# A change to a kernel

A Trainium2 kernel in Tile. Each change is traced through the code before it is run; then its result is given, and at the end why.

## The inputs

From the reference program:

~~~python
D_MODEL = 1024
BATCH = 1
SEQ = 256
DEPTH = 2
N_MIXERS = 2
HEAD_DIM = 64
MEM_LEN = 256
MEM_HEADS = 4
MEM_WIDTH = MEM_HEADS * HEAD_DIM
MIX_WIDTH = D_MODEL - MEM_WIDTH
CONV_WIDTH = 31
MOBA_HEADS = MIX_WIDTH // HEAD_DIM
MOBA_BLOCK = 256
MOBA_TOPK = 3
Q_CHUNK = 64
N_GROUPS = 4
EXPERTS_PER_GROUP = 8
EXPERT_TOPK = 2
D_EXPERT = 512
LN_EPS = 1e-5
DEEPNORM_ALPHA = (2 * DEPTH) ** 0.25
DEEPNORM_BETA = (8 * DEPTH) ** -0.25
N_CONV_LAYERS = (DEPTH + 1) // 2
N_MOBA_LAYERS = DEPTH // 2
kernel_name = "hybrid_conformer_moba_memxattn_hmoe_deepnorm"
_drawn_inputs = setup_inputs
def setup_inputs(seed: int = 0) -> dict:
    key = jax.random.key(seed)
    ks = jax.random.split(key, 24)
    f32 = jnp.float32
    nrm = lambda k, shape, scale: jax.random.normal(k, shape, f32) * scale
    na, nb, L = N_CONV_LAYERS, N_MOBA_LAYERS, DEPTH
    G, E, F, D = N_GROUPS, EXPERTS_PER_GROUP, D_EXPERT, D_MODEL
    return {
        "x": nrm(ks[0], (BATCH, SEQ, D), 1.0),
        "mem": nrm(ks[1], (BATCH, MEM_LEN, D), 1.0),
        "w_mem_kv": nrm(ks[2], (D, 2 * MEM_WIDTH), D ** -0.5),
        "conv_w_in": nrm(ks[3], (na, D, 2 * MIX_WIDTH + MEM_WIDTH), D ** -0.5),
        "conv_dw_w": nrm(ks[4], (na, CONV_WIDTH, MIX_WIDTH), CONV_WIDTH ** -0.5),
        "conv_dw_b": nrm(ks[5], (na, MIX_WIDTH), 0.02),
        "conv_ln_g": 1.0 + nrm(ks[6], (na, MIX_WIDTH), 0.02),
        "conv_ln_b": nrm(ks[7], (na, MIX_WIDTH), 0.02),
        "moba_w_in": nrm(ks[8], (nb, D, 3 * MIX_WIDTH + MEM_WIDTH), D ** -0.5),
        "w_o": nrm(ks[9], (L, D, D), D ** -0.5 * DEEPNORM_BETA),
        "ln1_g": 1.0 + nrm(ks[10], (L, D), 0.02),
        "ln1_b": nrm(ks[11], (L, D), 0.02),
        "w_rg": nrm(ks[12], (L, D, G), D ** -0.5),
        "b_rg": nrm(ks[13], (L, G), 0.01),
        "w_re": nrm(ks[14], (L, D, G * E), D ** -0.5),
        "b_re": nrm(ks[15], (L, G * E), 0.01),
        "w_gate": nrm(ks[16], (L, G, E, D, F), D ** -0.5),
        "w_up": nrm(ks[17], (L, G, E, D, F), D ** -0.5),
        "w_down": nrm(ks[18], (L, G, E, F, D), F ** -0.5 * DEEPNORM_BETA),
        "ln2_g": 1.0 + nrm(ks[19], (L, D), 0.02),
        "ln2_b": nrm(ks[20], (L, D), 0.02),
    }
def setup_inputs(seed=0):
    import zlib
    import numpy as np
    out = dict(_drawn_inputs(seed))
    spreads = {}
    factors = {'conv_dw_b': 4.578, 'conv_ln_g': 8.0, 'conv_ln_b': 18.682, 'b_rg': 25.757, 'b_re': 8.0}
    for name, (base, spread) in spreads.items():
        noise = np.random.default_rng([zlib.crc32(name.encode()), seed]).standard_normal(out[name].shape)
        drawn = base * np.exp(spread * noise) if base else spread * noise
        out[name] = __import__('jax').numpy.asarray(drawn.astype(out[name].dtype))
    for name, factor in factors.items():
        out[name] = (out[name] * factor).astype(out[name].dtype)
    return out
~~~

## The kernel

This version passes the check below. Parts that the changes do not touch are left out, as marked.

~~~python
from contextlib import ExitStack
import concourse.bass as bass
import concourse.tile as tile
from concourse import mybir
from concourse._compat import with_exitstack
F32 = mybir.dt.float32
F32R = mybir.dt.float32r
BF = mybir.dt.bfloat16
I32 = mybir.dt.int32
U32 = mybir.dt.uint32
AF = mybir.ActivationFunctionType
OP = mybir.AluOpType
AX = mybir.AxisListType
PSUM = bass.MemoryType.PSUM
S = 256
D = 1024
NT = S // 128
J = D // 128
F = 512
HD = 64
P = 128
MIX = 768
MC = MIX // 128
CW = 31
NG = 4
EG = 8
NE = NG * EG
NL = 8 + NE
NSTAT = 4
NDYN = NE - NSTAT
STAT = slice(EG - 1, EG * NSTAT, EG)
NWIDE = 2
MAXOVER = 5
ALPHA = 4.0 ** 0.25
EPS = 1e-5
NEG = -1e30
FAR = 1e5
HW = 288
NB = 22
LATE = 1
NQ = 6
NV = 5
def _plan():
    h = lambda k: [("d", k, 128, 0)]
    d = lambda k: [("d", k, 64, 0), ("d", k + 1, 64, 64)]
    q = lambda k: [("d", k + i, 32, 32 * i) for i in range(4)]
    s = lambda k: [("s", k, 64, 0), ("s", k + 1, 64, 64)]
    return [s(0), s(2), q(16), h(0), d(2), h(1), d(4), q(20), d(6), d(8), d(10), d(12), d(14), q(24)]
class Blank:
    def __getattr__(self, name):
        return self
    def __call__(self, *args, **kwargs):
        return self
    __getitem__ = __gt__ = __call__
    def __enter__(self):
        return self
    def __exit__(self, *args):
        return None
def trunk(tc, *args):
    trace = body(Blank(), None, *[Blank() for _ in args])
    for i in range(len(trace) - 1, 0, -1):
        trace[i - 1] = min(trace[i - 1], trace[i])
    body(tc, trace, *args)
@with_exitstack
def body(ctx, tc, ahead, x, mem, w_mem_kv, conv_w_in, conv_dw_w, conv_dw_b, conv_ln_g, conv_ln_b,
          moba_w_in, w_o, ln1_g, ln1_b, w_rg, b_rg, w_re, b_re, w_gate, w_up, w_down,
          ln2_g, ln2_b, out):
    nc = tc.nc
    keep = ctx.enter_context(tc.tile_pool(name="keep", bufs=1))
    big = ctx.enter_context(tc.tile_pool(name="big", bufs=NB))
    wk = ctx.enter_context(tc.tile_pool(name="wk", bufs=1))
    ps = ctx.enter_context(tc.tile_pool(name="ps", bufs=4, space=PSUM))
    dr = ctx.enter_context(tc.tile_pool(name="dr", bufs=1, space=bass.MemoryType.DRAM))
    ctx.enter_context(tc.manual_schedule())
    def pa():
        return ps.tile([P, 512], F32, name="pa", tag="pa")
    def pb():
        return ps.tile([P, 512], F32, name="pb", tag="pb")
    def t1(name, dt=F32):
        return wk.tile([P, 256], dt, name=name, tag="t1", bufs=3)
    def t2(name, dt=F32):
        return wk.tile([P, 512], dt, name=name, tag="t2", bufs=3)
    def xt(shape, name):
        return wk.tile(shape, F32, name=name, tag="xg", bufs=1)
    def ot(shape, name):
        return wk.tile(shape, F32, name=name, tag="o", bufs=2)
    def small(shape, name, dt=F32, bufs=1):
        return wk.tile(shape, dt, name=name, tag=name, bufs=bufs)
    flip = [0]
    def evac(o, i):
        flip[0] ^= 1
        if flip[0]:
            nc.scalar.copy(o, i)
        else:
            nc.vector.tensor_copy(o, i)
    def rsqrt(o, v):
        nc.gpsimd.tensor_scalar(o, v, EPS, None, op0=OP.add)
        nc.gpsimd.tensor_tensor(o, o, mhalf[:, :o.shape[1]], op=OP.pow)
    use = {"a": 0, "done": 0, "loads": 0, "gates": [None]}
    todo, have, trace = [], {}, []
    def pump():
        while todo and ahead and use["loads"] < ahead[max(len(trace) - 1, 0)]:
            key, load, gate = todo[0]
            if gate not in use["gates"]:
                return
            todo.pop(0)
            use["loads"] += 1
            have[key] = load(big.tile([P, 2048], F32, name="w", tag="big"))
    def changed():
        trace.append(NB - use["a"] + use["done"])
        pump()
    def act(name, dt=F32):
        use["a"] += 1
        changed()
        return big.tile([P, 2048], dt, name=name, tag="big")
    def free(n=1):
        use["a"] -= n
        changed()
    def opened(gate):
        use["gates"].append(gate)
        pump()
    def want(key, load, gate=None):
        todo.append((key, load, gate))
    def held(key):
        return have[key] if ahead else tc
    def done(key):
        have.pop(key, None)
        use["done"] += 1
        changed()
    def view(ref, ap):
        return bass.AP(tensor=ref.tensor, offset=ref.offset, ap=ap) if ahead else ref
    def one(a, r):
        return a[bass.ds(r, 1)] if ahead else a
    def load_cols(src, c):
        def load(t_):
            o = t_.rearrange("p (j f) -> p j f", j=J)
            nc.sync.dma_start(o, src[:, c:c + 256].rearrange("(j p) f -> p j f", p=P))
            return t_
        return load
    def load_rows(src, r):
        def load(t_):
            nc.sync.dma_start(t_.rearrange("p (c d) -> p c d", c=2),
                              src[r:r + 256, :].rearrange("(c p) d -> p c d", p=P))
            return t_
        return load
    def load_gb(g, b):
        def load(t_):
            for i, r in enumerate((g, b)):
                nc.sync.dma_start(t_[:, i * D:(i + 1) * D],
                                  view(r, [[0, P], [1, D]]))
            return t_
        return load
    kvd = dr.tile([P, 1024], F32, name="kvd")
    def load_kv(t_):
        nc.sync.dma_start(t_[:, :1024], kvd)
        return t_
    wg_all = w_gate.rearrange("l g e d f -> (l g e) d f")
    wu_all = w_up.rearrange("l g e d f -> (l g e) d f")
    wd_all = w_down.rearrange("l g e f d -> (l g e) f d")
    def load_part(part, half, e):
        def load(t_):
            if part < 2:
                v = (wg_all, wu_all)[part][bass.ds(e(), 1)].rearrange("o (j p) f -> p (o j) f", p=P)
                o = t_.rearrange("p (j f) -> p j f", j=J // 2)
                nc.sync.dma_start(o, v[:, half * (J // 2):(half + 1) * (J // 2), :])
                return o
            v = wd_all[bass.ds(e(), 1)].rearrange("o (c p) d -> p (o c) d", p=P)
            o = t_.rearrange("p (c d) -> p c d", c=2)
            nc.sync.dma_start(o, v[:, 2 * half:2 * half + 2, :])
            return o
        return load
# ... lines 172 to 174 left out
    def expert(l, kind, k):
        if kind == "s":
            return lambda: l * NE + STAT.start + k * EG
        reg = []
        def e():
            if not reg:
                reg.append(nc.sync.value_load(eids[l][0:1, k:k + 1], min_val=l * NE,
                                              max_val=l * NE + NE - 1))
            return reg[0]
        return e
    def want_moe(l):
        for experts in plan:
            for kind, k, _, _ in experts:
                e = expert(l, kind, k)
                for part in range(3):
                    for half in range(2):
                        want(("e", l, kind, k, part, half), load_part(part, half, e),
                             None if kind == "s" else ("moe", l))
    xn = [[keep.tile([P, 512], F32, name=f"xn{t}{h}") for h in range(2)] for t in range(NT)]
    for t in range(NT):
        for h in range(2):
            nc.sync.dma_start(xn[t][h], x[0, t * P:(t + 1) * P, h * 512:(h + 1) * 512])
    crow = xt([CW + 5, MIX], "crow")
    nc.vector.memset(crow, 0.0)
    nc.scalar.dma_start(crow[0:CW, :], conv_dw_w[0])
    nc.scalar.dma_start(crow[CW + 1:CW + 2, :], conv_dw_b)
    nc.scalar.dma_start(crow[CW + 2:CW + 3, :], conv_ln_g)
    nc.scalar.dma_start(crow[CW + 3:CW + 4, :], conv_ln_b)
    for b in range(3):
        for i in range(2):
            want(("cv", b, i), load_cols(conv_w_in[0], i * MIX + b * 256))
    want("mem", lambda t_: (nc.sync.dma_start(t_.rearrange("p (t d) -> p t d", t=NT),
                                              mem[0].rearrange("(t p) d -> p t d", p=P)),
                            t_.rearrange("p (t d) -> p t d", t=NT))[1])
    want(("kv", 0), load_cols(w_mem_kv, 0))
    want(("qm", 0), load_cols(conv_w_in[0], 2 * MIX))
    want(("kv", 1), load_cols(w_mem_kv, 256))
    for b in (3, 0, 1, 2):
        want(("wo", 0, b), load_rows(w_o[0], 256 * b), {3: 0, 0: 1}.get(b, 2))
    want(("gb", 0, 1), load_gb(ln1_g[0], ln1_b[0]))
    want_moe(0)
    want(("qm", 1), load_cols(moba_w_in[0], 3 * MIX))
    want(("gb", 0, 2), load_gb(ln2_g[0], ln2_b[0]))
    want("kv", load_kv)
    for i in range(3):
        want(("v", i), load_cols(moba_w_in[0], 2 * MIX + 256 * i))
    for b in range(3):
        for i in range(2):
            want(("qk", b, i), load_cols(moba_w_in[0], i * MIX + b * 256))
            if (b, i) in ((0, 1), (2, 0)):
                want(("wo", 1, 3 - 3 * b // 2), load_rows(w_o[1], 768 - 384 * b))
    for b in (1, 2):
        want(("wo", 1, b), load_rows(w_o[1], 256 * b))
    want(("gb", 1, 1), load_gb(ln1_g[1], ln1_b[1]))
    want_moe(1)
    want(("gb", 1, 2), load_gb(ln2_g[1], ln2_b[1]))
    pump()
    rws = []
    rbias = keep.tile([1, NL], F32, name="rbias")
    nc.gpsimd.memset(rbias, NEG)
    diff = t1("diff")
    nc.gpsimd.iota(diff[:, :P], pattern=[[1, P]], base=0, channel_multiplier=-1,
                   allow_small_or_imprecise_dtypes=True)
    ident = keep.tile([P, P], F32, name="ident")
    nc.vector.tensor_scalar(ident, diff[:, :P], 0.0, None, op0=OP.is_equal)
    alpha = keep.tile([P, P], F32, name="alpha")
    nc.vector.tensor_scalar(alpha, ident, ALPHA, None, op0=OP.mult)
    upper = t1("upper")
    nc.vector.tensor_scalar(upper[:, :P], diff[:, :P], 0.0, None, op0=OP.is_gt)
    cmask = keep.tile([P, P], BF, name="cmask")
    nc.vector.tensor_scalar(cmask, upper[:, :P], NEG, None, op0=OP.mult)
    ident_b = keep.tile([P, P], BF, name="ident_b")
    nc.vector.tensor_copy(ident_b, ident)
    upper_b = keep.tile([P, P], BF, name="upper_b")
    nc.vector.tensor_copy(upper_b, upper[:, :P])
    ones_b = keep.tile([P, P], BF, name="ones_b")
    nc.vector.memset(ones_b, 1.0)
    mhalf = keep.tile([P, 2], F32, name="mhalf")
    nc.vector.memset(mhalf, -0.5)
    avg = wk.tile([P, P], F32, name="avg", tag="oh", bufs=2)
    nc.vector.memset(avg, 1.0 / MIX)
    iota = keep.tile([P, P], F32, name="iota")
    nc.gpsimd.iota(iota, pattern=[[1, P]], base=0, channel_multiplier=0,
                   allow_small_or_imprecise_dtypes=True)
    offrow = keep.tile([NE, NE], F32, name="offrow")
    for g, experts in enumerate(plan):
        for kind, k, n, lo in experts:
            c = NDYN + k if kind == "s" else k
            nc.gpsimd.memset(offrow[:, c:c + 1], float(128 * g + lo))
    ecol = keep.tile([NE, 1], F32, name="ecol")
    nc.gpsimd.iota(ecol, pattern=[[0, 1]], base=0, channel_multiplier=1,
                   allow_small_or_imprecise_dtypes=True)
    krow = keep.tile([NE, NE], F32, name="krow")
    nc.vector.tensor_scalar(krow, iota[:NE, :NE], -1.0, None, op0=OP.mult)
    nc.vector.tensor_scalar(krow[:, STAT], krow[:, STAT], 1e6, -1e6, op0=OP.mult, op1=OP.add)
    kcol = keep.tile([NE, 1], F32, name="kcol")
    kdg = t1("kdg")
    nc.vector.scalar_tensor_tensor(kdg[:NE, :NE], krow, 1.0, ident[:NE, :NE], op0=OP.mult, op1=OP.mult,
                                   accum_out=kcol)
    def router_load(l):
        rws_ = xt([P, 2, J, NL], "rw")
        rw = rws_[:, 0]
        nc.gpsimd.memset(rw[:, :, NG:8], 0.0)
        nc.sync.dma_start(rbias[:, :NG], b_rg[l:l + 1])
        nc.sync.dma_start(rbias[:, 8:], b_re[l:l + 1])
        nc.sync.dma_start(rw[:, :, :NG], w_rg[l].rearrange("(j p) g -> p j g", p=P))
        nc.sync.dma_start(rw[:, :, 8:], w_re[l].rearrange("(j p) g -> p j g", p=P))
        rows = wk.tile([2 * J, P], F32, name="rows", tag="oh", bufs=2)
        nc.sync.dma_start(rows[:J], ln1_g[l].rearrange("(j p) -> j p", p=P))
        nc.sync.dma_start(rows[J:], ln1_b[l].rearrange("(j p) -> j p", p=P))
        rws.append((rw, rws_[:, 1], rows))
    def split(key, i, by, eng=nc.vector):
        t_ = held(key)
        a = act("hl", F32R)
        hi, lo = a[:, :1024], a[:, 1024:]
        src = t_[:, i * 1024:(i + 1) * 1024]
        if by == "f":
            src = t_.rearrange("p (j f) -> p j f", j=J)[:, :, i * P:(i + 1) * P]
            hi, lo = [v.rearrange("p (j f) -> p j f", j=J) for v in (hi, lo)]
        nc.scalar.copy(hi, src)
        eng.tensor_sub(lo, src, hi.bitcast(F32))
        if i:
            done(key)
        return hi, lo
    class Feed:
        def __init__(self, seq):
            self.seq, self.n, self.ready = seq, 0, []
        def ahead(self, n):
            while len(self.ready) < n and self.n < len(self.seq):
                self.ready.append(split(*self.seq[self.n]))
                self.n += 1
        def take(self, n=2):
            self.ahead(n + 1)
            return self.ready.pop(0)
    def split_psum(hi, lo, src):
        nc.scalar.copy(hi, src)
        nc.vector.tensor_sub(lo, src, hi.bitcast(F32))
    def now(t, j):
        return xn[t][j // 4][:, (j % 4) * P:(j % 4 + 1) * P]
    def turned(src, name, order=((0, 0), (0, 1), (1, 0), (1, 1)), beside=None):
        hi = act(name, F32R)
        lo = act(name, F32R)
        hv = hi.rearrange("p (j s) -> p j s", j=J)
        lv = lo.rearrange("p (j s) -> p j s", j=J)
        for t, half in order:
            jj = 4 * half
            p_ = pb()
            for j in range(jj, jj + 4):
                nc.tensor.transpose(p_[:, (j - jj) * P:(j - jj + 1) * P], src(t, j), ident)
            o = (slice(None), slice(jj, jj + 4), slice(t * P, (t + 1) * P))
            split_psum(hv[o], lv[o], p_.rearrange("p (j s) -> p j s", j=4))
            if beside:
                beside(t, half)
        return hv, lv
    def three(o, lhs, rhs, n):
        k = 0
        for a, b in ((0, 0), (0, 1), (1, 0)):
            for j in range(n):
                nc.tensor.matmul(o, lhsT=lhs(a, j), rhs=rhs(b, j), start=k == 0, stop=k == 3 * n - 1)
                k += 1
    def proj_T(o, w, xT):
        three(o, lambda a, j: w[a][:, j, :], lambda b, j: xT[b][:, j, :], J)
    def proj(o, xT, t, w):
        wv = [[a.rearrange("p (j f) -> p j f", j=J // 2) for a in h] for h in w]
        three(o, lambda a, j: xT[a][:, j, t * P:(t + 1) * P],
              lambda b, j: wv[j // 4][b][:, j % 4, :], J)
    def attend(items, causal, room=None):
        n0 = 128 if causal else 256
        spans = [(0, n0), (n0, n0 + 256)]
        heads = []
        for qT, kT, v, put in items:
# ... lines 346 to 350 left out
            for t in range(NT):
                a, b = spans[t]
                cuts = [(a, b - P), (b - P, b)] if causal else [(a, b)]
                for c, d in cuts:
                    for hh, s_ in enumerate(two):
                        r = slice(hh * HD, (hh + 1) * HD)
                        if d > c:
                            nc.tensor.matmul(s_[:, c:d], lhsT=qT[r, t * P:(t + 1) * P], rhs=kT[r, c - a:d - a],
                                             start=not causal and t == 0, stop=t == NT - 1 and d == b)
            heads += two
        done_ = []
        pr_ = room() if room else act("apr").rearrange("p (h s) -> p h s", h=4)
        for s_ in heads:
            st = small([P, 8], "ast", bufs=4)
# ... lines 365 to 380 left out
        for i in range(len(items)):
            yield
            for hh in range(2):
                pr = done_[2 * i + hh][1]
                p_ = pb()
                for n, (kt, t) in enumerate(blocks):
                    a = spans[t][0] + kt * P
                    nc.tensor.transpose(p_[:, n * P:(n + 1) * P], pr[:, a:a + P], ident)
                n = len(blocks)
                evac(pr[:, :n * P], p_[:, :n * P])
        yield
        for i, (qT, kT, v, put) in enumerate(items):
            y_ = pb()
            for t in range(NT):
                kts = [kt for kt, t_ in blocks if t_ == t]
                for kt in kts:
                    n = blocks.index((kt, t))
                    for hh in range(2):
                        r = slice(hh * HD, (hh + 1) * HD)
                        nc.tensor.matmul(y_[r, t * P:(t + 1) * P], lhsT=v[:, kt, r],
                                         rhs=done_[2 * i + hh][1][:, n * P:(n + 1) * P], start=kt == kts[0],
                                         stop=kt == kts[-1])
            put(y_[:, :256])
        if not room:
            free()
    class Acc:
        def __init__(self):
            self.at = [[None, None] for _ in range(NT)]
        def add(self, t, half, lhsT, rhs, stop=False):
            start = self.at[t][half] is None
            if start:
                self.at[t][half] = pa()
            nc.tensor.matmul(self.at[t][half], lhsT=lhsT, rhs=rhs, start=start, stop=stop)
    def residual(acc, t, half):
        acc.add(t, half, alpha, xn[t][half])
    def norm_stats(acc, t):
        st = small([P, 2, 6], "lst", bufs=2)
        mv = small([P, 4], "lmv", bufs=2)
        for half in range(2):
            nc.vector.bn_stats(st[:, half, :], acc.at[t][half])
        nc.vector.bn_aggr(mv[:, 0:2], st.rearrange("p a b -> p (a b)"))
        rsqrt(mv[:, 2:3], mv[:, 1:2])
        return mv
    def norm_apply(acc, t, mv, gb, halves=range(2)):
        for half in halves:
            c = slice(half * 512, (half + 1) * 512)
            cb = slice(D + half * 512, D + (half + 1) * 512)
            o = xn[t][half]
            nc.vector.scalar_tensor_tensor(o, acc.at[t][half], mv[:, 0:1], gb[:, c],
                                           op0=OP.subtract, op1=OP.mult)
            nc.vector.scalar_tensor_tensor(o, o, mv[:, 2:3], gb[:, cb],
                                           op0=OP.mult, op1=OP.add)
    def norm_beside(acc, t, mv, gb, half):
        o = xn[t][half]
        nc.vector.scalar_tensor_tensor(mv[:, 3:4], mv[:, 0:1], -1.0, mv[:, 2:3], op0=OP.mult, op1=OP.mult)
        nc.scalar.activation(o, acc.at[t][half], AF.Identity, bias=mv[:, 3:4], scale=mv[:, 2:3])
        nc.gpsimd.tensor_mul(o, o, gb[:, half * 512:(half + 1) * 512])
        nc.gpsimd.tensor_add(o, o, gb[:, D + half * 512:D + (half + 1) * 512])
    def out_proj(acc, y, w, ts=range(NT), halves=range(2), stop=False):
        for t in ts:
            for half in halves:
                for k, (a, b) in enumerate(((0, 0), (0, 1), (1, 0))):
                    acc.add(t, half, y[a][:, t * P:(t + 1) * P], w[b][:, half * 512:(half + 1) * 512],
                            stop and k == 2)
    def conv_layer():
        acc = Acc()
        xT = turned(now, "xT")
        cv_ = act("cv")
        cv = cv_[:, :MC * S].rearrange("p (c s) -> p c s", c=MC)
        npc = MC * (CW + 5)
        pct = cv_[:, MC * S:MC * S + npc].rearrange("p (c k) -> p c k", c=MC)
        id32 = cv_[:, MC * S + npc:MC * S + npc + 32]
        wrc = cv_[:, 2048 - MC * 32:].rearrange("p (c b q) -> p c b q", c=MC, b=4)
        hd = dr.tile([MC, P * HW], F32, name="hd")
        wdg, hsrc = {}, {}
        def columns():
            pp = pb()
            for c in range(MC):
                nc.tensor.transpose(pp[:, c * 64:c * 64 + CW + 5], crow[:, c * P:(c + 1) * P],
                                    ident[:CW + 5, :CW + 5])
            nc.vector.tensor_copy(pct, pp[:, :MC * 64].rearrange("p (c k) -> p c k", c=MC)[:, :, :CW + 5])
            for b in range(4):
                for r in range(4):
                    nc.gpsimd.tensor_copy(wrc[32 * r:32 * r + 32, :, b, :], pct[32 * b:32 * b + 32, :, r:32:4])
            nc.vector.tensor_reduce(id32, ident.rearrange("p (r c) -> p c r", r=4), axis=AX.X, op=OP.add)
        def taps(b):
            w_ = act("wdg").rearrange("p (n c) -> p n c", c=32)
            nc.gpsimd.tensor_tensor(
                w_, wrc[:, 2 * b:2 * b + 2].rearrange("p c b q -> p (c b q)")[:, :, None].to_broadcast(
                    [P, 64, 32]),
                id32[:, None, :].to_broadcast([P, 64, 32]), op=OP.mult)
            wdg[b] = w_.rearrange("p (i b q) c -> p i b q c", i=2, b=4)
        feed = Feed([(("cv", b, i), h, "f") for b in range(3) for i in range(2) for h in range(2)]
                    + [(("kv", 0), h, "f") for h in range(2)] + [(("qm", 0), h, "f") for h in range(2)]
                    + [(("kv", 1), h, "r") for h in range(2)]
                    + [(("wo", 0, b), h, "r") for b in (3, 0, 1, 2) for h in range(2)])
        def halves(o, xT, n=2):
            for i in range(2):
                proj_T(o[:, i * 256:(i + 1) * 256], feed.take(n), xT)
                free()
        def glu(b):
            p_, g_ = pb(), pb()
            halves(p_, xT)
            if b == 0:
                columns()
            else:
                last_taps(b - 1)
            halves(g_, xT)
            sg = t2("sg")
            nc.scalar.activation(sg, g_, AF.Sigmoid)
            hh = xt([P, 2, HW], "h") if b == 0 else None
            for i in range(2):
                h = hh[:, i] if b == 0 else ot([P, HW], "h") if b == 1 else t2("h")[:, :HW]
                nc.gpsimd.memset(h[:, 0:CW - 1], 0.0)
                nc.gpsimd.memset(h[:, CW - 1 + S:], 0.0)
                k = slice(i * S, (i + 1) * S)
                nc.vector.tensor_mul(h[:, CW - 1:CW - 1 + S], p_[:, k], sg[:, k])
                nc.sync.dma_start(view(hd[2 * b + i], [[HW, 4], [4 * HW, 32], [1, HW]]), h)
                hsrc[2 * b + i] = h
            opened(b)
            if b < 2:
                for c in (2 * b, 2 * b + 1):
                    hs[c] = shifted(c)
        def last_taps(b):
            for c in (2 * b, 2 * b + 1):
                o, h = cv[:, c], hsrc.pop(c)
                for k in range(CW - 1, 4 * NQ - 1, -1):
                    w_ = pct[:, c, k:k + 1]
                    if k == CW - 1:
                        nc.vector.tensor_scalar(o, h[:, k:k + S], w_, pct[:, c, CW + 1:CW + 2], op0=OP.mult,
                                                op1=OP.add)
                    elif k > CW - 1 - NV:
                        nc.vector.scalar_tensor_tensor(o, h[:, k:k + S], w_, o, op0=OP.mult, op1=OP.add)
                    else:
                        m = t1("tap")
                        nc.scalar.mul(m, h[:, k:k + S], w_)
                        nc.gpsimd.tensor_add(o, o, m)
        def shifted(c, eng=nc.sync):
            hs = act("hs")
            v = hd[c]
            eng.dma_start(hs[:, :4 * HW - 3], view(v, [[1, 4], [4 * HW, 32], [1, 4 * HW - 3]]))
            return hs[:, :4 * HW].rearrange("p (b s) -> p b s", b=4)
        def conv(c, hs):
            p_ = pb()
            w_ = wdg[c // 2][:, c % 2]
            for q in range(NQ):
                for b in range(4):
                    nc.tensor.matmul(p_[32 * b:32 * b + 32, :S], lhsT=w_[:, b, q, :],
                                     rhs=hs[:, b, 4 * q:4 * q + S], start=q == 0, stop=q == NQ - 1)
            nc.vector.tensor_add(cv[:, c], p_[:, :S], cv[:, c])
        hs = {}
        feed.ahead(2)
        for t in range(NT):
            for half in range(2):
                residual(acc, t, half)
        glu(0)
        taps(0)
        glu(1)
        mem_ = held("mem")
        mT = turned(lambda t, j: mem_[:, t, j * P:(j + 1) * P], "mT")
        done("mem")
        taps(1)
        glu(2)
        p_ = pb()
        halves(p_, mT)
        last_taps(2)
        memk, memv = [ot([P, 2, S], "mkv") for _ in range(2)]
        nc.scalar.copy(memk, p_.rearrange("p (c s) -> p c s", c=2))
        qT = xt([P, 2, S], "qmT")
        p_ = pb()
        halves(p_, xT, 0)
        nc.scalar.mul(qT, p_.rearrange("p (c s) -> p c s", c=2), 0.125)
        free(2)
        where = {c: (i // 4, i % 4) for i, c in enumerate((6, 7, 0, 1, 2, 3, 4, 5))}
        yt = {}
        def y(c, i):
            n, k = where[c]
            if n not in yt:
                yt[n] = act("y", F32R).rearrange("p (i c s) -> p i c s", i=2, c=J // 2)
            return yt[n][:, i, k]
        def put(c):
            return lambda y_: split_psum(y(c, 0), y(c, 1), y_)
        rooms = []
        def room(i):
            def get():
                if i == 0:
                    rooms.append(act("apr").rearrange("p (h s) -> p h s", h=4))
                return rooms[0][:, 2 * i:2 * i + 2]
            return get
        ats = [attend([(qT[:, c], memk[:, c], memv[:, :, c * P:(c + 1) * P], put(MC + c))], False, room(c))
               for c in range(2)]
        csum = t1("csum")
        for c in range(MC):
            conv(c, hs.pop(c))
            if c < 2:
                hs[c + 4] = shifted(c + 4, nc.scalar)
            free(1 + c % 2)
            if 0 < c < MC - 1:
                nc.vector.tensor_add(csum, cv[:, c], cv[:, 0] if c == 1 else csum)
            if c < 2:
                next(ats[c])
            if c == 0:
                taps(2)
            if c == 2:
                router_load(0)
            if c > 1:
                feed.ahead((2, 4, 4, 4)[c - 2])
        mu = pb()
        nc.tensor.matmul(mu[:, :S], lhsT=avg, rhs=csum, start=True, stop=False)
        nc.tensor.matmul(mu[:, :S], lhsT=avg, rhs=cv[:, MC - 1], start=False, stop=True)
        vs = t1("vs")
        sq_ = act("sq").rearrange("p (c s) -> p c s", c=8)
        sqs = []
        for c in range(MC):
            nc.vector.tensor_sub(cv[:, c], cv[:, c], mu[:, :S])
            sqs.append(vs if c == 0 else t1("sq") if c == 1 else sq_[:, c - 2])
            nc.scalar.activation(sqs[c], cv[:, c], AF.Square)
            if c >= 2:
                nc.vector.tensor_add(vs, vs, sqs[c - 1])
        pv = pb()
        w = [feed.take(0), feed.take(0)]
        for t in range(2):
            proj(pv[:, t * 256:(t + 1) * 256], mT, t, w)
        free(4)
        nc.scalar.copy(memv, pv.rearrange("p (c s) -> p c s", c=2))
        var = pb()
        for i, v in enumerate((vs, sqs[-1])):
            nc.tensor.matmul(var[:, :S], lhsT=avg, rhs=v, start=i == 0, stop=i == 1)
        col = small([P, 4], "ccol")
        dg = t1("cdg").rearrange("p (t s) -> p t s", t=2)
        for t in range(2):
            nc.vector.scalar_tensor_tensor(dg[:, t], var[:, t * P:(t + 1) * P], 1.0, ident, op0=OP.mult,
                                           op1=OP.mult, accum_out=col[:, t:t + 1])
        rsqrt(col[:, 2:4], col[:, 0:2])
        for i, v in enumerate((memk, memv)):
            nc.gpsimd.dma_start(kvd[:, i * 512:(i + 1) * 512].rearrange("p (c s) -> p c s", c=2), v)
        for a in ats:
            next(a)
        for a in ats:
            next(a, None)
        free()
        feed.ahead(4)
        rs = pb()
        for t in range(2):
            nc.tensor.transpose(rs[:, t * P:(t + 1) * P], col[:, 2 + t:3 + t].to_broadcast([P, P]), ident)
        rstd = sq_[:, 6]
        nc.scalar.copy(rstd, rs[:, :S])
        ys = {}
        def silu(c):
            ys[c] = sq_[:, c]
            nc.vector.tensor_mul(ys[c], cv[:, c], rstd)
            nc.scalar.activation(ys[c], ys[c], AF.Silu, bias=pct[:, c, CW + 3:CW + 4],
                                 scale=pct[:, c, CW + 2:CW + 3])
        def ysplit(c):
            nc.vector.tensor_copy(y(c, 0), ys[c])
            nc.vector.tensor_sub(y(c, 1), ys[c], y(c, 0).bitcast(F32))
        def wo(c, w, *a):
            out_proj(acc, (y(c, 0), y(c, 1)), w, *a)
        silu(0)
# ... lines 640 to 646 left out
        silu(5)
        free()
        for c in range(3, 6):
            ysplit(c)
        free()
        for c in (6, 7, 0, 1):
            wo(c, feed.take())
            free()
        free()
        w = [feed.take() for _ in range(4)]
        for c in range(2, 6):
            wo(c, w[c - 2], (0,), range(2), c == 5)
        yield acc, 0
        for c in range(2, 6):
            wo(c, w[c - 2], (1,), range(2), c == 5)
            free()
        free()
        yield acc, 1
        yield None
    def moba_layer():
        feed = Feed([(("qm", 1), 0, "f", nc.gpsimd), (("qm", 1), 1, "f")]
                    + [(("v", i), h, "r") for i in range(3) for h in range(2)]
                    + [(("qk", 0, i), h, "f") for i in range(2) for h in range(2)]
                    + [(("wo", 1, 3), h, "r") for h in range(2)]
                    + [(("qk", 1, i), h, "f") for i in range(2) for h in range(2)]
                    + [(("qk", 2, 0), h, "f") for h in range(2)]
                    + [(("wo", 1, 0), 0, "r")]
                    + [(("qk", 2, 1), h, "f") for h in range(2)]
                    + [(("wo", 1, 0), 1, "r")]
                    + [(("wo", 1, b), h, "r") for b in range(1, 3) for h in range(2)])
        feed.ahead(1)
        yield
        acc = Acc()
        xT = turned(now, "xT", ((0, 0), (1, 0), (0, 1), (1, 1)),
                    lambda t, half: t + half == 0 and residual(acc, t, half))
        v_ = act("v")
        v = v_[:, :2 * MIX].rearrange("p (t c) -> p t c", t=2)
        qmT = v_[:, 2 * MIX:].rearrange("p (c s) -> p c s", c=2)
        qkb = act("qkb").rearrange("p (b c i s) -> p b c i s", b=2, c=2, i=2)
        where = {c: (i // 4, i % 4) for i, c in enumerate((6, 7, 0, 1, 2, 3, 4, 5))}
        yt = {}
        def y(c, i):
            n, k = where[c]
            if n not in yt:
                yt[n] = act("y", F32R).rearrange("p (i c s) -> p i c s", i=2, c=J // 2)
            return yt[n][:, i, k]
        def put(c):
            return lambda y_: split_psum(y(c, 0), y(c, 1), y_)
        def halves(p_):
            for c in range(2):
                proj_T(p_[:, c * 256:(c + 1) * 256], feed.take(), xT)
                free()
        def qm():
            p_ = pb()
            halves(p_)
            nc.scalar.mul(qmT, p_.rearrange("p (c s) -> p c s", c=2), 0.125)
        def val(i):
            p_ = pb()
            w = [feed.take(), feed.take()]
            for t in range(NT):
                proj(p_[:, t * 256:(t + 1) * 256], xT, t, w)
            free(2)
            evac(v[:, :, i * 256:(i + 1) * 256], p_.rearrange("p (t c) -> p t c", t=2))
        def qk(b, i):
            p_ = pb()
            halves(p_)
            o = qkb[:, b % 2, :, i, :]
            if i == 0:
                nc.scalar.mul(o, p_.rearrange("p (c s) -> p c s", c=2), 0.125)
            else:
                nc.vector.tensor_copy(o, p_.rearrange("p (c s) -> p c s", c=2))
        def batch(*cs):
            it = []
            for c in cs:
                if c >= MC:
                    i = c - MC
                    it.append((qmT[:, i], memk[:, i], memv[:, :, i * P:(i + 1) * P], put(c)))
                else:
                    o = qkb[:, (c // 2) % 2, c % 2]
                    it.append((o[:, 0], o[:, 1], v[:, :, c * P:(c + 1) * P], put(c)))
            a = attend(it, cs[0] < MC)
            next(a)
            return a
        def wo(c, w, *a):
            out_proj(acc, (y(c, 0), y(c, 1)), w, *a)
        def wo1(c):
            wo(c, feed.take())
            free()
        router_load(1)
        mkv = held("kv")
        memk, memv = [mkv[:, i * 512:(i + 1) * 512].rearrange("p (c s) -> p c s", c=2) for i in range(2)]
# ... lines 738 to 741 left out
        val(2)
        next(m_)
        next(m_)
        qk(0, 0)
        next(m_, None)
        done("kv")
        qk(0, 1)
# ... lines 749 to 751 left out
        qk(1, 0)
        next(a)
        qk(1, 1)
        next(a)
        a, b = batch(2, 3), a
        next(b, None)
        qk(2, 0)
        wo1(0)
        next(a)
        qk(2, 1)
        free(2)
        next(a)
        a, b = batch(4, 5), a
        wo1(1)
        free()
        next(b, None)
        for t, half in ((0, 1), (1, 0), (1, 1)):
            residual(acc, t, half)
        w = [feed.take() for _ in range(4)]
        wo(2, w[0])
        free()
        next(a)
        wo(3, w[1], (0,))
        next(a)
        next(a, None)
        free(2)
        for c in (4, 5):
            wo(c, w[c - 2], (0,), range(2), c == 5)
        yield acc, 0
        for c in (3, 4, 5):
            wo(c, w[c - 2], (1,), range(2), c == 5)
            free()
        free()
        yield acc, 1
        yield None
    def one_hot(sm):
        oh = [wk.tile([P, P], F32, name="oh", tag="oh", bufs=2) for _ in range(NT)]
        for t in range(NT):
            nc.vector.tensor_scalar(oh[t], iota, sm[:, t:t + 1], None, op0=OP.is_equal)
        for t in range(NT):
            nc.vector.scalar_tensor_tensor(oh[t], iota, sm[:, 2 + t:3 + t], oh[t],
                                           op0=OP.is_equal, op1=OP.add)
        return oh
    class Gather:
        def __init__(self, oh):
            self.oh, self.ps = oh, [pb(), pb()]
        def add(self, t, half):
            for i in range(4):
                nc.tensor.matmul(self.ps[half][:, i * P:(i + 1) * P], lhsT=now(t, 4 * half + i), rhs=self.oh[t],
                                 start=t == 0 and i == 0, stop=t == NT - 1 and i == 3)
        def tile(self, t):
            for half in range(2):
                self.add(t, half)
        def get(self, copy, xg=None):
            if xg is None:
                xg = xt([P, J, P], "xg")
            for half in range(2):
                copy(xg[:, 4 * half:4 * half + 4], self.ps[half].rearrange("p (j s) -> p j s", j=4))
            return xg
    def gather(oh, xg=None):
        if xg is None:
            xg = xt([P, J, P], "xg")
        for jj in range(0, J, 4):
            p_ = pb().rearrange("p (j s) -> p j s", j=4)
            for j in range(jj, jj + 4):
                for t in range(NT):
                    nc.tensor.matmul(p_[:, j - jj], lhsT=now(t, j), rhs=oh[t], start=t == 0,
                                     stop=t == NT - 1)
            evac(xg[:, jj:jj + 4], p_)
        return xg
    class Unit:
        def __init__(self, w, n, xs, used):
            self.w, self.n, self.xs, self.used = w, n, xs, used
            self.nb = P // n
            self.fw = F // self.nb
            self.dw = D // self.nb
        def _up(self, o_, part, mid=None):
            n, fw = self.n, self.fw
            for j in range(J):
                wj = self.w[part](j)
                for b in range(self.nb):
                    nc.tensor.matmul(o_[b * n:(b + 1) * n, :], lhsT=self.xs[:, j, :],
                                     rhs=wj[:, b * fw:(b + 1) * fw], start=j == 0, stop=j == J - 1)
                if j == 3:
                    self.used(part, 0)
                    if mid:
                        mid()
            self.used(part, 1)
        def gate(self, mid=None):
            fw = self.fw
            if self.nb == 1:
                g_ = pb()
            else:
                self.b_ = pb()
                g_ = self.b_[:, :fw]
            self._up(g_, 0, mid)
            self.h = t2("h")
            nc.scalar.activation(self.h[:, :fw], g_, AF.Silu)
        def up(self):
            fw = self.fw
            u_ = pb() if self.nb == 1 else self.b_[:, fw:2 * fw]
            self._up(u_, 1)
            nc.vector.tensor_mul(self.h[:, :fw], u_, self.h[:, :fw])
        def turn(self):
            fw = self.fw
            p_ = pb()
            for b in range(fw // P):
                nc.tensor.transpose(p_[:, b * P:(b + 1) * P], self.h[:, b * P:(b + 1) * P], ident)
            self.hT = t2("hT")
            evac(self.hT[:, :fw], p_[:, :fw])
        def down(self, o, lo):
# ... lines 863 to 865 left out
            def chunk(c):
                b, i = divmod(c, nt)
                return self.hT[:, i * P + b * n:i * P + b * n + n]
            ds = [pb(), pb()] if nb == 1 else [pb()]
            for cc in (0, 2):
                for b in range(max(nb, 2)):
                    for c in (cc, cc + 1):
                        if nb == 1:
                            nc.tensor.matmul(ds[b], lhsT=chunk(c), rhs=wd(c, b * 512, (b + 1) * 512),
                                             start=c == 0, stop=c == 3)
                        else:
                            nc.tensor.matmul(ds[0][b * n:(b + 1) * n, :dw], lhsT=chunk(c),
                                             rhs=wd(c, b * dw, (b + 1) * dw), start=c == 0, stop=c == 3)
# ... lines 879 to 884 left out
    def otile():
        return [ot([P, 512], "o") for _ in range(2)]
    def scatter(acc, pt, o, k, stop):
        for t in range(NT):
            for half in range(2):
                acc.add(t, half, pt[:k, t * P:(t + 1) * P], o[half][:k, :], stop)
    def moe(l, mixer, after=None):
# ... lines 892 to 894 left out
        p_ = pb()
# ... lines 896 to 917 left out
        def turn_tokens(t):
            for half in range(2):
                p_ = pb()
                for i in range(4):
                    nc.tensor.transpose(p_[:, i * P:(i + 1) * P], now(t, 4 * half + i), ident)
                x1T[t, half] = t2("x1T")
                (nc.vector.tensor_copy if t and half else nc.scalar.copy)(x1T[t, half], p_)
        def route(t):
            p_ = pb()
            for j in range(J):
                if t and j == J - 2:
                    fresh.add(0, 0, alpha, xn[0][0])
                    nc.tensor.matmul(pre[:, 0], lhsT=upper_b, rhs=msum[:, 0], start=True, stop=True)
                nc.tensor.matmul(p_[:, :NL], lhsT=x1T[t, j // 4][:, (j % 4) * P:(j % 4 + 1) * P],
                                 rhs=(rwg if t else rw)[:, j, :], start=j == 0, stop=False)
            nc.tensor.matmul(p_[:, :NL], lhsT=ident[0:1, 0:1].to_broadcast([1, P]),
                             rhs=rows[0:1, :NL] if t else rbias, start=False, stop=True)
            nc.scalar.copy(lg[:, t], p_[:, :NL])
# ... lines 936 to 952 left out
        def static(g, ts=range(NT), oh=None):
            if oh is None:
                oh = [wk.tile([P, P], F32, name="oh", tag="oh", bufs=2) for _ in ts]
            for t in ts:
                nc.vector.tensor_tensor(oh[t].rearrange("p (k s) -> p k s", k=2),
                                        iota[:, None, :P // 2].to_broadcast([P, 2, P // 2]),
                                        s0[t][:, 2 * g:2 * g + 2, None].to_broadcast([P, 2, P // 2]),
                                        op=OP.is_equal)
            return oh
        s0 = [small([P, NSTAT], f"s0{t}") for t in range(NT)]
        def static_slots(t):
            nc.vector.tensor_scalar(s0[t], msum[:, t, STAT], -FAR, FAR, op0=OP.mult, op1=OP.add)
            nc.vector.tensor_add(s0[t], s0[t], pre[:, t, STAT])
        pre = pb()[:, 0:64].rearrange("p (t e) -> p t e", t=NT)
        oh = [wk.tile([P, P], F32, name="oh", tag="oh", bufs=2) for _ in range(NT)]
# ... lines 968 to 973 left out
        p_ = pb()
# ... lines 975 to 977 left out
        for half, eng in ((0, nc.gpsimd), (1, nc.gpsimd)):
# ... lines 979 to 988 left out
        xgs[0].tile(0)
# ... lines 990 to 1002 left out
        xgs[0].tile(1)
# ... lines 1004 to 1006 left out
        def picked(o, v):
            prod = t1("prod")[:, :4 * NE].rearrange("p (k t e) -> p k t e", k=2, t=NT)
            nc.vector.tensor_tensor(prod, m12, v[:, None].to_broadcast([P, 2, NT, NE]), op=OP.mult)
            nc.vector.tensor_reduce(o, prod.rearrange("p k t e -> p (k t) e"), axis=AX.X, op=OP.add)
# ... lines 1011 to 1031 left out
        def order():
            nc.tensor.matmul(pid[:1, :NE], lhsT=ecol, rhs=kr[:, 2], start=True, stop=True)
            for i, o_ in ((2, offb), (3, capb)):
                nc.tensor.matmul(o_, lhsT=e32[:, i:i + 1].to_broadcast([NE, P]), rhs=ident[:NE, :NE],
                                 start=True, stop=True)
            nc.tensor.matmul(pid[:1, 32:33], lhsT=e32[:, 6:7], rhs=mhalf[:NE, 0:1], start=True, stop=True)
# ... lines 1038 to 1055 left out
        def slots(g):
            sm = small([P, 4], "sm", bufs=3)
            nc.vector.tensor_scalar(sm, sw[:, 0:4], -128.0 * g, None, op0=OP.add)
            return sm
        def spots(sm):
            ow = t1("ow").rearrange("p (t s) -> p t s", t=NT)
            ow2 = t1("ow2").rearrange("p (t s) -> p t s", t=NT)
            for k, o_ in ((0, ow), (1, ow2)):
                for t in range(NT):
                    i = 2 * k + t
                    nc.vector.tensor_scalar(o_[:, t], iota, sm[:, i:i + 1], sw[:, 4 + i:5 + i],
                                            op0=OP.is_equal, op1=OP.mult)
            nc.vector.tensor_add(ow, ow, ow2)
            return ow
        def spots_turned(ow):
            p_ = pb()
            for t in range(NT):
                nc.tensor.transpose(p_[:, t * P:(t + 1) * P], ow[:, t], ident)
            pt = t1("pt")
            evac(pt, p_[:, :S])
            return pt
# ... lines 1077 to 1109 left out
                def piece(src):
                    count[0] += 1
                    i = count[0] % 3
                    t_ = t2("wpc") if i == 2 else room[:, J * P + i * 512:J * P + (i + 1) * 512]
                    nc.gpsimd.dma_start(t_, src)
                    return t_
                def up_piece(a):
                    v = one(a, r).rearrange("o (j p) f -> p (o j) f", p=P)
                    return lambda j: piece(v[:, j, :])
# ... lines 1119 to 1139 left out
        def turn(i):
            if i >= 0:
                live[i].turn()
        def down(i):
            if i < 0:
                return
            g, key, n, lo, end = flow[i]
            if g not in otiles:
                otiles[g] = otile()
            live.pop(i).down(otiles[g], lo)
        def spread(i):
            if i < 0 or not flow[i][4] or flow[i][0] not in otiles:
                return
            g = flow[i][0]
            k = max(lo + n for g_, _, n, lo, _ in flow if g_ == g)
            scatter(acc, pts.pop(g), otiles.pop(g), k, g == ngrp - 1)
        ow = []
        def turn_spots():
            if ow:
                g, o = ow.pop()
                pts[g] = spots_turned(o)
        def weight(key, part):
            if part < 2:
                return lambda j: held(key + (part, j // 4))[:, j % 4, :]
            return lambda c, a, b: held(key + (2, c // 2))[:, c % 2, a:b]
        def used(key):
            return lambda part, half: done(key + (part, half))
# ... lines 1167 to 1228 left out
_INS = ["x", "mem", "w_mem_kv", "conv_w_in", "conv_dw_w", "conv_dw_b", "conv_ln_g", "conv_ln_b",
        "moba_w_in", "w_o", "ln1_g", "ln1_b", "w_rg", "b_rg", "w_re", "b_re", "w_gate", "w_up",
        "w_down", "ln2_g", "ln2_b"]
_OUTS = [((1, S, D), "float32")]
def kernel(**inputs):
# ... lines 1234 to 1240 left out
    for name in _INS:
        a = _np.ascontiguousarray(_np.asarray(inputs[name]))
        arrays[f"in_{name}_dram"] = a
        args.append(nc.dram_tensor(f"in_{name}_dram", a.shape, _mybir.dt.from_np(a.dtype),
                                   kind="ExternalInput").ap())
    for i, (shape, dtype) in enumerate(_OUTS):
        args.append(nc.dram_tensor(f"out_{i}_dram", shape, _mybir.dt.from_np(_np.dtype(dtype)),
# ... lines 1248 to 1253 left out
~~~

## The check

Each version is built for the chip and then run in the instruction-level simulator with its race detector on. The run must end, and the outputs must be finite and agree with the reference within bounds. A version can fail by a data race, a semaphore race, a deadlock, NaN or inf, wrong values, a read of memory that it has not written, or a refusal by the build. The simulator fills memory that was never written with NaN and refuses most reads of bytes that still belong to an earlier tile. Tile gives a tile its slot at its first write; tiles of one tag take their slots in the order in which the code first writes them, while other ready work may be reordered; a deadlock over slots is found when the kernel is built. The race detector takes semaphore waits and drains, with what follows from them, as order. Queue order serves between TensorE's matmuls and transposes, except in the row-tile case below; on another engine it does not order a compute instruction's write after an earlier compute instruction's read, whatever the distance. It also counts as data races, when nothing orders them, two engines on one PSUM bank and 32-partition quadrant, reads included; two matmuls from different row tiles of one tiling mode into one bank and quadrant; and two Pool instructions in which different Q7 cores both read or both write the same 16 partitions, the cores being counted from each operand's start partition. A wait on an engine's compute instruction covers its earlier compute instructions. Most reads of SBUF or PSUM bytes last written under another tensor's name are refused, padding included.

## Change 1, to the kernel above

~~~diff
--- before.py
+++ after.py
@@ -38,8 +38,7 @@
 HW = 288
 NB = 22
 LATE = 1
-NQ = 6
-NV = 5
+NQ = 7
 def _plan():
     h = lambda k: [("d", k, 128, 0)]
     d = lambda k: [("d", k, 64, 0), ("d", k + 1, 64, 64)]
@@ -210,7 +209,7 @@
     want(("qm", 0), load_cols(conv_w_in[0], 2 * MIX))
     want(("kv", 1), load_cols(w_mem_kv, 256))
     for b in (3, 0, 1, 2):
-        want(("wo", 0, b), load_rows(w_o[0], 256 * b), {3: 0, 0: 1}.get(b, 2))
+        want(("wo", 0, b), load_rows(w_o[0], 256 * b))
     want(("gb", 0, 1), load_gb(ln1_g[0], ln1_b[0]))
     want_moe(0)
     want(("qm", 1), load_cols(moba_w_in[0], 3 * MIX))
@@ -451,8 +450,7 @@
         pct = cv_[:, MC * S:MC * S + npc].rearrange("p (c k) -> p c k", c=MC)
         id32 = cv_[:, MC * S + npc:MC * S + npc + 32]
         wrc = cv_[:, 2048 - MC * 32:].rearrange("p (c b q) -> p c b q", c=MC, b=4)
-        hd = dr.tile([MC, P * HW], F32, name="hd")
-        wdg, hsrc = {}, {}
+        wdg, hsrc, hs = {}, {}, {}
         def columns():
             pp = pb()
             for c in range(MC):
@@ -479,12 +477,17 @@
                 proj_T(o[:, i * 256:(i + 1) * 256], feed.take(n), xT)
                 free()
         def glu(b):
-            p_, g_ = pb(), pb()
+            p_ = pb()
             halves(p_, xT)
             if b == 0:
                 columns()
             else:
                 last_taps(b - 1)
+                shifted(b - 1)
+            if b == 2:
+                conv(0)
+                conv(1)
+            g_ = pb()
             halves(g_, xT)
             sg = t2("sg")
             nc.scalar.activation(sg, g_, AF.Sigmoid)
@@ -495,40 +498,45 @@
                 nc.gpsimd.memset(h[:, CW - 1 + S:], 0.0)
                 k = slice(i * S, (i + 1) * S)
                 nc.vector.tensor_mul(h[:, CW - 1:CW - 1 + S], p_[:, k], sg[:, k])
-                nc.sync.dma_start(view(hd[2 * b + i], [[HW, 4], [4 * HW, 32], [1, HW]]), h)
                 hsrc[2 * b + i] = h
-            opened(b)
-            if b < 2:
-                for c in (2 * b, 2 * b + 1):
-                    hs[c] = shifted(c)
         def last_taps(b):
             for c in (2 * b, 2 * b + 1):
-                o, h = cv[:, c], hsrc.pop(c)
+                o, h = cv[:, c], hsrc[c]
                 for k in range(CW - 1, 4 * NQ - 1, -1):
                     w_ = pct[:, c, k:k + 1]
                     if k == CW - 1:
                         nc.vector.tensor_scalar(o, h[:, k:k + S], w_, pct[:, c, CW + 1:CW + 2], op0=OP.mult,
                                                 op1=OP.add)
-                    elif k > CW - 1 - NV:
+                    else:
                         nc.vector.scalar_tensor_tensor(o, h[:, k:k + S], w_, o, op0=OP.mult, op1=OP.add)
-                    else:
-                        m = t1("tap")
-                        nc.scalar.mul(m, h[:, k:k + S], w_)
-                        nc.gpsimd.tensor_add(o, o, m)
-        def shifted(c, eng=nc.sync):
-            hs = act("hs")
-            v = hd[c]
-            eng.dma_start(hs[:, :4 * HW - 3], view(v, [[1, 4], [4 * HW, 32], [1, 4 * HW - 3]]))
-            return hs[:, :4 * HW].rearrange("p (b s) -> p b s", b=4)
-        def conv(c, hs):
+        def shifted(n):
+            Z = 4 * (NQ - 1)
+            for c in (2 * n, 2 * n + 1):
+                h = hsrc.pop(c)
+                hs[c] = act("hs")[:, :4 * HW].rearrange("p (b s) -> p b s", b=4)
+                nc.gpsimd.memset(hs[c][:, :, :Z], 0.0)
+                for b in (0, 2):
+                    p_ = pb()
+                    for i in (b, b + 1):
+                        for r in range(4):
+                            nc.tensor.matmul(p_[32 * r:32 * r + 32, (i - b) * S:(i - b + 1) * S],
+                                             lhsT=ident[:, 32 * i:32 * i + 32], rhs=h[:, Z + r:Z + r + S],
+                                             start=True, stop=True)
+                    (nc.vector.tensor_copy if b else nc.scalar.copy)(
+                        hs[c][:, b:b + 2, Z:Z + S], p_.rearrange("p (b s) -> p b s", b=2))
+        def conv(c):
             p_ = pb()
             w_ = wdg[c // 2][:, c % 2]
+            h = hs.pop(c)
             for q in range(NQ):
                 for b in range(4):
                     nc.tensor.matmul(p_[32 * b:32 * b + 32, :S], lhsT=w_[:, b, q, :],
-                                     rhs=hs[:, b, 4 * q:4 * q + S], start=q == 0, stop=q == NQ - 1)
+                                     rhs=h[:, b, 4 * q:4 * q + S], start=q == 0, stop=q == NQ - 1)
             nc.vector.tensor_add(cv[:, c], p_[:, :S], cv[:, c])
-        hs = {}
+            free(1 + c % 2)
+            if 0 < c < MC - 1:
+                nc.vector.tensor_add(csum, cv[:, c], cv[:, 0] if c == 1 else csum)
+        csum = t1("csum")
         feed.ahead(2)
         for t in range(NT):
             for half in range(2):
@@ -544,6 +552,10 @@
         p_ = pb()
         halves(p_, mT)
         last_taps(2)
+        shifted(2)
+        taps(2)
+        conv(2)
+        conv(3)
         memk, memv = [ot([P, 2, S], "mkv") for _ in range(2)]
         nc.scalar.copy(memk, p_.rearrange("p (c s) -> p c s", c=2))
         qT = xt([P, 2, S], "qmT")
@@ -569,22 +581,13 @@
             return get
         ats = [attend([(qT[:, c], memk[:, c], memv[:, :, c * P:(c + 1) * P], put(MC + c))], False, room(c))
                for c in range(2)]
-        csum = t1("csum")
-        for c in range(MC):
-            conv(c, hs.pop(c))
-            if c < 2:
-                hs[c + 4] = shifted(c + 4, nc.scalar)
-            free(1 + c % 2)
-            if 0 < c < MC - 1:
-                nc.vector.tensor_add(csum, cv[:, c], cv[:, 0] if c == 1 else csum)
-            if c < 2:
-                next(ats[c])
-            if c == 0:
-                taps(2)
-            if c == 2:
-                router_load(0)
-            if c > 1:
-                feed.ahead((2, 4, 4, 4)[c - 2])
+        next(ats[0])
+        conv(4)
+        router_load(0)
+        feed.ahead(2)
+        next(ats[1])
+        conv(5)
+        feed.ahead(4)
         mu = pb()
         nc.tensor.matmul(mu[:, :S], lhsT=avg, rhs=csum, start=True, stop=False)
         nc.tensor.matmul(mu[:, :S], lhsT=avg, rhs=cv[:, MC - 1], start=False, stop=True)
~~~

### Trace

1. Hunks in order.
- `NQ` 6→7, `NV` removed: TensorE takes taps 0–27, VectorE taps 28–30.
- The `("wo", 0, b)` loads lose their gates.
- DRAM tile `hd` removed; `hs` dict moved up.
- `glu`: `g_ = pb()` moves behind `last_taps`, `shifted(b - 1)` and, for b = 2, `conv(0)`, `conv(1)`; tag `pb`.
- The DMA to `hd`, `opened(b)` and the DMA `shifted` go; `last_taps` loses the scalar/gpsimd branch.
- New `shifted(n)`: `act("hs")` (tag `big`), a gpsimd memset, two `pb()` tiles per c, 16 matmuls, two copies.
- `conv(c)` takes over `free` and the `csum` add; `csum = t1("csum")` moves up (tag `t1`, 3 slots).
- `shifted(2)`, `taps(2)`, `conv(2)`, `conv(3)` stand between `halves(p_, mT)` and the `memk` copy.
- The c loop becomes `conv(4)`, `conv(5)` around `next(ats[0])`, `next(ats[1])`.

2. Values of `shifted`. Z = 4·6 = 24. `lhsT=ident[:, 32 * i:32 * i + 32]` selects channel 32i+m, so `p_[32r+m, (i-b)·256+s] = h[32i+m, 24+r+s]`, and `hs[32r+m, i, 24+s]` holds it. The old DMA gave `hs[32r+m, i, x] = h[32i+m, x+r]`; the new data agree for x = 24..279. For x < 24, x+r ≤ 26 < 30, where `h[:, 0:CW - 1]` is zeroed, so the memset of `[:, :, :Z]` is the right value. The largest source column is 24+3+255 = 282 < 286, inside the written part of `h`.

3. Reads in `conv`. `h[:, b, 4 * q:4 * q + S]`: q = 0 reads 0..255, q = 3 reads 12..267, q = 6 reads 24..279. Columns 280..287 are never written and never read. `w_[:, b, q, :]` has 8 entries in q; `wrc` holds tap r+4q, so q = 6 gives taps 24..27. `range(30, 27, -1)` covers 30, 29, 28, the bias entering at 30. All 31 taps appear once.

4. PSUM legality in `shifted`. Each matmul contracts 128 partitions, so no row tiles are involved; outputs start at partitions 0, 32, 64, 96, the same form as `conv`. Every matmul has `start=True, stop=True`. The Trainium skill, "PSUM — Partial Sum Buffer", states that such a matmul clears bits and not data, so columns 0..255 survive the start on columns 256..511. Each `p_` has one reader, scalar for b = 0 and vector for b = 2, on different tiles.

5. Does tag `pb` (4 slots) run out in `glu`? First-write order in `glu(1)`: p_, four tiles of `shifted(0)`, g_. p_ is held until `tensor_mul(h..., p_[:, k], sg[:, k])`. Each `shifted` tile is released by its copy, which needs a `big` slot and no `pb` slot, so three slots rotate. `glu(2)`: p_, four `shifted(1)` tiles, two `conv` tiles released by `tensor_add(cv[:, c], ...)`, then g_. After `glu(2)`, the `halves(p_, mT)` tile is held to the `memk` copy while four plus two tiles rotate. One long holder each time leaves room.

6. The tail. `next(ats[0])` writes the two score tiles `two`; their allocation is in left-out lines of `attend`. If they are `pb` tiles, the first holds two, `conv(4)` uses a third and releases it, the second takes two, and `conv(5)` needs a slot freed by the softmax lines before the first `yield`. In the old order `conv(2)` came after both `next` calls in the same way, and needed `pb()` with both attends advanced; the release point is left out and is not guessed.

7. Tag `t2` (3 slots). `glu(2)` writes `sg`, h4, h5. `sg` is released after the second `tensor_mul`. h4 and h5 are now held until the `shifted(2)` matmuls. Between those points only `halves(p_, mT)` and `last_taps(2)` run, neither with a `t2` tile, so nothing queues for a slot.

8. Tags `o` and `xg`. `ot` h2, h3 (2 slots) are last read in `shifted(1)` inside `glu(2)`, before `memk`, `memv` are written. `crow` is read by `columns()` before `hh` is written; `hh` is last read in `shifted(0)`; `qT` follows later. `router_load(0)` writes `rw` (tag `xg`, 1 slot) after `next(ats[0])` but before `next(ats[1])`. Here is a new order: `ats[1]` reads `qT[:, 1]` in its score matmuls, and `rw` needs the slot that `qT` holds.

9. Does that order close a cycle? In the old code `router_load(0)` ran at c = 2, after both `next` calls. Now the code writes `nc.gpsimd.memset(rw[:, :, NG:8], 0.0)` and sync DMAs into `rw`, then `feed.ahead(2)`, then the matmuls `lhsT=qT[r, ...]` that release `qT`. The memset waits for the slot, the slot waits for those matmuls. The matmuls need `qT` and `memk`, both written earlier, and PSUM. They need nothing from gpsimd or from sync behind the `rw` writes, provided TensorE reaches them. TensorE instructions before them are `conv(4)` and earlier, whose inputs (`hs[4]`, `taps(2)` on gpsimd) are issued before `router_load`. `feed.ahead(2)` adds `split` work on scalar and vector: feed entries 16, 17 are `("kv", 1)`, read through `held`.

10. Is `("kv", 1)` loaded ahead of the blocked sync DMAs? `held(key)` reads `have[key]`, filled when `pump` traces the load. `halves(p_, xT, 0)` left the feed empty; `feed.ahead(2)` calls `held` first, so the load was traced before it. `router_load` calls no `changed()`, so the load precedes the `rw` DMAs on sync. The second split uses the same key. Loads pumped by `done` come behind the `rw` DMAs, and the score matmuls do not use them. On queues in code order no wait cycle forms.

11. What remains is the slot grant. Under `tc.manual_schedule()` the code order puts the first write of `rw` before the last read of `qT` in a one-slot tag. The tile `rw` cannot get its slot at that program point; whether the scheduler passes over a stalled gpsimd and sync instruction and goes on to later TensorE work is not settled by printed lines, though other ready work may be reordered. `rows` in the same call takes tag `oh` (2 slots) beside `avg`, which fits.

12. Tag `big`. Counts: `cv` +1; `shifted(0)` +2 and `taps(0)` +1 are freed by `free(1)`, `free(2)` in `conv(0)`, `conv(1)`, after their last matmul; likewise for pairs 2, 3 and 4, 5. Peak at `taps(2)`: cv, xT 2, mT 2, wdg1, wdg2, hs2..5, and feed splits 2 (`take(2)` leaves two ready): 13 of 22. `pump` bounds loads by the trace minimum. The removed gates kept `wo` loads behind the `hd` DMAs, which are gone; the feed needs at most two or three weight keys resident.

13. `csum`: first written in `conv(1)` as cv1+cv0, after `conv(0)`; c = 2, 3, 4 accumulate; c = 5 is added by the `mu` matmul. Other `t1` tiles in that span: none printed, `tap` being removed. GpSimd neighbours: the `hs` memsets and `h` memsets write different tiles from partition 0, each core on its own 16 partitions.

14. Weighing. Indices, padding and PSUM counts close. The riskiest item is `rw` written before `next(ats[1])` on the one-slot tag `xg`. Steps 9 and 10 show that the releasing matmuls depend on nothing behind the stalled writes, and the softmax of `ats[1]` after them can wait harmlessly. A build deadlock is possible, not certain. The riskiest new access, `rhs=h[:, b, 4 * q:4 * q + S]`, is closed by the memset of `[:, :, :Z]` and the copies to `Z:Z + S`. A pass is forecast, with deadlock the main alternative.

Verdict before the run: it passes the check (chance of passing: 62 in 100).

### Result

The version passed the check. It also gave the right result on a Trainium2 chip.

## Why change 1 passed

A near version failed with a data race:

~~~text
PsumBankConflict: PSUM bank conflict (core 0): PE WRITE(pb_439) and the earlier PE WRITE(pb_439) both use PSUM bank 3, partitions 0-31, and nothing orders them: the earlier instruction is PE instruction #171 and engine PE is only synchronized with PE instructions through #122. PSUM collision: two Tensor Engine matmuls from different row tiles (stationary operands at SBUF partitions 0 and 32, tiling mode 32x32) write the same PSUM bank quadrant (partitions 0-31 and 0-31) without ordering. The PE array runs different row tiles of one tiling mode concurrently; on trn2 this is NRT error 1004 (PSUM_COLLISION) at 4 or more fp32 columns per matmul and silently wrong sums at 1-2 columns.
[cut]
~~~

From that version to this one:

~~~diff
--- before.py
+++ after.py
@@ -520,7 +520,7 @@
                     for i in (b, b + 1):
                         for r in range(4):
-                            k = slice(32 * i, 32 * i + 32)
                             nc.tensor.matmul(p_[32 * r:32 * r + 32, (i - b) * S:(i - b + 1) * S],
-                                             lhsT=ident[k, k], rhs=h[k, Z + r:Z + r + S], start=True, stop=True)
+                                             lhsT=ident[:, 32 * i:32 * i + 32], rhs=h[:, Z + r:Z + r + S],
+                                             start=True, stop=True)
                     (nc.vector.tensor_copy if b else nc.scalar.copy)(
                         hs[c][:, b:b + 2, Z:Z + S], p_.rearrange("p (b s) -> p b s", b=2))
~~~

The easiest place to break is the selection matmul in the new `shifted`. For i = b and i = b+1, two matmuls write the same tile `p_`, which is one bank, on the same partitions `32 * r:32 * r + 32` and in different columns. With `lhsT=ident[:, 32 * i:32 * i + 32]` and `rhs=h[:, Z + r:Z + r + S]`, both operands start at partition 0 and span 128 partitions. All eight matmuls of a tile therefore share one row tile, and by the check's rule queue order on TensorE orders them.

The near version used `ident[k, k]` and `h[k, ...]`. These select the same values, but for b = 0 they start at partition 0 (i = 0) and 32 (i = 1). Its message names those two starts and partitions 0-31 of `pb_439`, so the pair is likely r = 0 with i = 0 and 1. The Trainium skill, "PSUM — Partial Sum Buffer", agrees with the message: different row tiles must not write one bank and quadrant at once, even on disjoint columns.

The values hold because `conv` reads columns 0..279: the memset covers 0..23, where the shifted `h` is zero, and the copies cover 24..279.

The trace in hindsight. Step 4 decided it: the 128-partition contraction leaves no row tiles, which is exactly what the near version lost. Steps 2 and 3 closed the values.

Step 10 is right in "The second split uses the same key". Splits 0–15 are consumed by then, and `feed.take(0)` fetches none ahead, so both splits 16 and 17 use `("kv", 1)`; its companion claim that the load precedes the `rw` DMAs also holds. 

Step 6 rested on left-out lines of `attend`. Step 11 left the slot grant for `rw` on tag `xg` open. The pass settles both: no slot deadlock arises.

To carry over. When a change adds selection or shift matmuls that pack several outputs into one PSUM tile, list the start partition and height of each `lhsT`. Matmuls from different row tiles of one tiling mode must not write one bank and quadrant when nothing orders them, whereas full-height operands with a column slice of the identity select the same rows from one row tile.
